# A change to a kernel

A Trainium2 kernel in raw Bass. Each change is traced through the code before it is run; then its result is given, and at the end why.

## The inputs

From the reference program:

~~~python
D_MODEL = 1024
BATCH = 1
SEQ = 512
DEPTH = 2
N_MIXERS = 2
N_DN_LAYERS = (DEPTH + 1) // 2
N_MLA_LAYERS = DEPTH // 2
DN_NK = 8
DN_NV = 16
DN_DK = 128
DN_DV = 128
DN_K_DIM = DN_NK * DN_DK
DN_V_DIM = DN_NV * DN_DV
DN_CONV_CH = 2 * DN_K_DIM + DN_V_DIM
DN_IN = DN_CONV_CH + DN_V_DIM + 4 * DN_NV
DN_CONV_W = 5
DN_CONV_PAD = DN_CONV_W // 2
DN_CHUNK = 64
MLA_H = 8
MLA_NOPE = 128
MLA_ROPE = 64
MLA_V = 128
MLA_QR = 384
MLA_KVR = 256
MLA_IN = MLA_QR + MLA_KVR + MLA_ROPE
MLA_ROPE_THETA = 10000.0
MLA_QBLOCK = 128
N_EXPERTS = 16
N_GROUPS = 4
EXPERTS_PER_GROUP = N_EXPERTS // N_GROUPS
TOP_K = 2
D_FF_EXPERT = 256
DEEPNORM_ALPHA = (2 * DEPTH) ** 0.25
DEEPNORM_BETA = (8 * DEPTH) ** -0.25
LN_EPS = 1e-5
RMS_EPS = 1e-6
kernel_name = "hybrid_deltanet_mla_grouped_moe_deepnorm"
~~~

The reference program's inputs, by name, type and shape:

~~~text
x: float32 [1, 512, 1024]
positions: int32 [1, 512]
dn_w_in: float32 [1, 1024, 6208]
dn_conv_w: float32 [1, 5, 4096]
dn_a_log: float32 [1, 2, 16]
dn_dt_bias: float32 [1, 2, 16]
dn_norm_w: float32 [1, 128]
dn_w_out: float32 [1, 2048, 1024]
mla_w_in: float32 [1, 1024, 704]
mla_q_norm: float32 [1, 384]
mla_w_qb: float32 [1, 384, 1536]
mla_kv_norm: float32 [1, 256]
mla_w_kvb: float32 [1, 256, 2048]
mla_w_out: float32 [1, 1024, 1024]
ln1_g: float32 [2, 1024]
ln1_b: float32 [2, 1024]
ln2_g: float32 [2, 1024]
ln2_b: float32 [2, 1024]
router_w: float32 [1024, 16]
router_bias: float32 [16]
moe_w_gate: float32 [2, 16, 1024, 256]
moe_w_up: float32 [2, 16, 1024, 256]
moe_w_down: float32 [2, 16, 256, 1024]
~~~

## The kernel

This version passes the check below. Parts that the changes do not touch are left out, as marked.

~~~python
from contextlib import ExitStack
import numpy as np
import concourse.bass as bass
from concourse import mybir
ALU = mybir.AluOpType
ACT = mybir.ActivationFunctionType
AX = mybir.AxisListType
F32 = mybir.dt.float32
P = 128
D = 1024
SEQ = 512
TT = SEQ // P
KD = D // P
ALPHA = 4.0 ** 0.25
LN_EPS = 1e-5
RMS_EPS = 1e-6
NK, NV, DH = 8, 16, 128
# ... lines 18 to 22 left out
NEG_EG, EG, BETA, COEF, EGL, GRAW = range(6)
# ... lines 24 to 32 left out
C_BLK = C_ROW + 8 * P
C_UNIT = C_BLK + P
C_SIDE = C_UNIT + 8
# ... lines 36 to 42 stand in the diff
    c[:, C_ID:C_ID + P] = r == q
    c[:, C_ONE:C_ONE + P] = 1.0
    c[:, C_TF:C_TF + P] = r <= q
# ... lines 46 to 52 left out
    i, j = np.arange(4)[:, None], np.arange(4)[None, :]
    c[:, C_JLT:C_JLT + 16] = (j < i).reshape(1, 16)
    c[:, C_BELOW:C_BELOW + 256] = (np.arange(16)[None, :] < np.arange(16)[:, None]).reshape(1, 256)
    c[:, C_NUM:C_NUM + 16] = np.arange(16)[None]
# ... lines 57 to 61 left out
    eight = np.arange(8)[None, :]
    c[:, C_UNIT:C_UNIT + 8] = r % 8 == eight
    c[:, C_SIDE:C_SIDE + 8] = eight > r % 8
# ... lines 65 to 70 stand in the diff
class Uses:
    def __init__(self, names):
        self.at, self.per, self.before, last = {}, {}, {}, {}
        for name, bank in names:
            self.before[name] = last.get(bank)
            last[bank] = name
            self.at[name] = (bank, self.per.get(bank, 0))
            self.per[bank] = self.per.get(bank, 0) + 1
def phase(nc, ctx, prefix="", left=None, behind=()):
# ... lines 80 to 86 left out
    def sem(name):
        made.append(nc.alloc_semaphore(name=prefix + name))
        return made[-1]
# ... lines 90 to 115 left out
    (step, count), = row.ap[1:]
# ... lines 117 to 124 left out
def delta_net(nc, t, dram):
# ... lines 126 to 128 left out
    c, ps, res, xT = t["const"], t["ps"], t["res"], t["xT"]
    ident, ones = c[:, C_ID:C_ID + P], c[:, C_ONE:C_ONE + P]
    tri = [c[:, C_TF:C_TF + P], c[:, C_TB:C_TB + P]]
    after = [c[:, C_SF:C_SF + P], c[:, C_SB:C_SB + P]]
    before = [after[1], after[0]]
    with ExitStack() as ctx:
        def sb(name, shape):
            return ctx.enter_context(nc.sbuf_tensor(name, shape, F32))
        sem = phase(nc, ctx)
# ... lines 138 to 199 left out
        osq_ready, oss_ready, og_ready, oT_ready, y_ready = (sem(n) for n in ("osq_ready", "oss_ready", "og_ready", "oT_ready", "y_ready"))
        tap_ready, first_tap_ready, res_scaled = sem("tap_ready"), sem("first_tap_ready"), sem("res_scaled")
        zeroed, zero_filled = sem("zeroed"), sem("zero_filled")
        rs_ready, kq_rs_ready = sem("rs_ready"), sem("kq_rs_ready")
        rs_added, kq_rs_added = sem("rs_added"), sem("kq_rs_added")
        cols_in, cols_turned, weighted, weights_summed = (sem(n) for n in ("cols_in", "cols_turned", "weighted", "weights_summed"))
        weights = wba[:].rearrange("p k (j e) -> p k j e", e=NE)
        rows = Arrival(nc, t, sb, sem, 0, summed=lambda n: (y_ready, 1 + 8 * (NK - 1) + n + 1))
        zeros = t["gains"][0:CAP, 1, 1]
        earlier = {0: 2, 1: 2, 2: 2, 3: 1, 4: 4, 5: 4, 6: 1, 7: 0}
        base = {b: n + FIRST_HEAD.per.get(b, 0) for b, n in earlier.items()}
        def read_of(name, i):
            h = i + 1
            if name[:-1] in ("tr", "proj", "z", "y", "oT", "end"):
# ... lines 214 to 216 left out
                return {"proj": (conv_ready, h * 4 + n + 1), "z": (zs_ready, i * 2 + n + 1),
                        "y": (y_ready, 1 + (i - 1) * 8 + n + 1), "end": (y_ready, 1 + i * 8 + n + 1), "oT": (oT_ready, 1 + i * 2 + n + 1)}[name[:-1]]
# ... lines 219 to 249 left out
        def merged(which, h, l, tt=None):
# ... lines 251 to 267 left out
        def _(sp):
# ... lines 269 to 298 left out
            sp.dma_start(tapr[0:4 * NK, 1], tap_rows[P:5 * 4 * NK]).then_inc(taps_in, 16)
# ... lines 300 to 302 left out
            sp.dma_start(c[:, C_ROW:], dram["const"][:, C_ROW:]).then_inc(rows_in, 16)
# ... lines 304 to 310 left out
            for rows, n in ((t["slots_x"], BLOCKS), (t["slots_y"][FETCHED * P:], 1)):
                blocks = rows.rearrange("(b p) n -> p b n", p=CAP)
                sp.dma_start(blocks, zeros.rearrange("p (a n) -> p a n", a=1).to_broadcast([CAP, n, D])).then_inc(zero_filled, 16)
            with sp.Fori(1, NK - 1) as n:
# ... lines 315 to 317 left out
            load_z(NK - 1, True)
            sp.wait_ge(zero_filled, 32)
# ... lines 320 to 325 stand in the diff
            sp.wait_ge(kq_ready, NK * 2)
            sp.wait_ge(dec_ready, NK * 2)
            load_gate_up(sp, t, dram, 0, 1)
            sp.wait_ge(qkd_ready, NK * 4)
            load_gate_up(sp, t, dram, 0, 2)
            sp.wait_ge(U_ready, NK * 2 * NL)
            load_down(sp, t, dram, 0, 1)
            sp.wait_ge(zs_ready, NK * 2)
            load_down(sp, t, dram, 0, 0)
            sp.wait_ge(o_step, 1 + NK * 8)
# ... lines 336 to 338 left out
        def _(pe):
# ... lines 340 to 433 left out
            def body(i, uses, with_next):
# ... lines 435 to 546 left out
                def turn_o():
                    banks = [begin(uses, f"oT{h}", i) for h in range(2)]
# ... lines 549 to 566 left out
                else:
                    for k in range(KD):
                        mm = pe.matmul(ps[3][:, 0:4 * NE], ones, wba[:, k], start=k == 0, stop=k == KD - 1)
                    mm.then_inc(weights_summed, 1)
                    turn_o()
                    for n in range(8):
                        for h in range(2):
# ... lines 574 to 584 stand in the diff
            turn_kq(FIRST_HEAD, -1, 0)
            scores(FIRST_HEAD, -1, 0)
            body(0, FIRST, True)
            with pe.Fori(1, NK - 1) as i:
                body(i, MAIN, True)
            body(NK - 1, LAST, False)
        @block.scalar
        def _(act):
# ... lines 593 to 597 left out
            for n in range(8):
# ... lines 599 to 601 left out
                act.copy(xT[:, half * 4:half * 4 + 4, tt * P:(tt + 1) * P], ps[b][:].rearrange("p (k n) -> p k n", k=4)).then_inc(xT_ready, 1)
            act.wait_ge(full[2], 1)
            act.copy(ba.rearrange("p t g -> p (t g)"), ps[2][:, 0:256]).then_inc(ba_ready, 1)
            act.wait_ge(ba_ready, 1)
            act.activation(tmp[:, 0], ba[:, :, 0:32], ACT.Exp, scale=-1.0).then_inc(beta_ready, 1)
# ... lines 607 to 611 left out
            act.activation(tmp[:, 2], tmp[:, 2], ACT.Ln, bias=1.0).then_inc(beta_ready, 1)
# ... lines 613 to 632 left out
            def take_gates(n):
# ... lines 634 to 638 left out
                for d in range(2):
                    ins = act.copy(bc[:, d].rearrange("p (h t) -> p h t", h=2), beta[:, d, 2 * n:2 * n + 2] if isinstance(n, int) else beta[:, d, bass.ds(2 * n, 2)])
# ... lines 641 to 796 left out
        def _(dve):
            links = {"base": 0, "i": 0, "per": 0, "k": 0}
            def step(ins):
                links["k"] += 1
                ins.then_inc(link, 1)
                dve.wait_ge(link, links["base"] + links["i"] * links["per"] + links["k"])
# ... lines 803 to 919 left out
            def body(i, uses, with_next, per):
# ... lines 921 to 954 left out
                        nc.vector.scalar_tensor_tensor(out=t["route_w"][:, layer], in0=total, scalar=-1.0 / D, in1=weights[:, :, 2 * layer], op0=ALU.mult, op1=ALU.add).then_inc(t["route_ready"], 1)
# ... lines 956 to 999 left out
                for st in range(4):
# ... lines 1001 to 1020 left out
                    for d in range(2):
# ... lines 1022 to 1025 left out
                        if st < 3:
                            for h in range(2):
                                if st == 0:
                                    ins = nc.vector.tensor_copy(St[:, d, h], bank[:, 256 + h * P:256 + (h + 1) * P])
                                else:
                                    ins = nc.vector.scalar_tensor_tensor(out=St[:, d, h], in0=St[:, d, h], scalar=gb[:, EGL * TT + tt, d, h:h + 1],
# ... lines 1032 to 1036 left out
                        if st == 0:
                            ins = nc.vector.tensor_copy(flat, bank[:, 0:256])
                        else:
                            ins = nc.vector.tensor_tensor(flat, flat, bank[:, 0:256], ALU.add)
# ... lines 1041 to 1090 left out
class Steps:
    def __init__(self, dve, link):
        self.dve, self.link, self.k = dve, link, 0
    def __call__(self, ins):
        self.k += 1
        ins.then_inc(self.link, 1)
        self.dve.wait_ge(self.link, self.k)
def row_stats(nc, t, n):
    return nc.vector.bn_stats(t["stats"][:, n // 2, n % 2], t["res"][:, n // 2, (n % 2) * 512:(n % 2 + 1) * 512])
NORMS = (("ln1_g", "ln1_b", 0), ("ln2_g", "ln2_b", 0), ("ln1_g", "ln1_b", 1), ("ln2_g", "ln2_b", 1))
def load_rows_of_norm(sp, t, dram, which):
    gain, bias, layer = NORMS[which]
    sp.dma_start(t["gains"][:, which % 2, 0], dram[gain][layer].partition_broadcast(P)).then_inc(t["gain_in"][which], 16)
    sp.dma_start(t["gains"][:, which % 2, 1], dram[bias][layer].partition_broadcast(P)).then_inc(t["gain_in"][which], 16)
class Arrival:
    def __init__(self, nc, t, sb, sem, which, banks=(4, 5, 6), summed=None):
# ... lines 1107 to 1112 stand in the diff
        for half in range(2):
            row_stats(self.nc, self.t, 2 * tt + half).then_inc(self.stats_ready, 1)
        dve.wait_ge(self.stats_ready, 2 * tt + 2)
        self.nc.vector.bn_aggr(self.mv[:, tt], self.t["stats"][:, tt].rearrange("p h s -> p (h s)")).then_inc(self.spread_ready, 1)
        dve.wait_ge(self.spread_ready, tt + 1)
# ... lines 1118 to 1128 stand in the diff
        dve.wait_ge(self.rstd_ready, tt + 1)
        self.nc.vector.scalar_tensor_tensor(out=rows, in0=rows, scalar=self.rstd[:, tt:tt + 1], in1=self.b, op0=ALU.mult, op1=ALU.add).then_inc(self.normed, 1)
    def root(self, pool, tt):
        pool.wait_ge(self.spread_ready, tt + 1)
        rsqrt(self.nc, self.t, pool, self.rstd[:, tt:tt + 1], self.mv[:, tt, 1:2], C_EPS_LN, self.rstd_added, tt + 1).then_inc(self.rstd_ready, 1)
    def on_gpsimd(self, pool):
        for tt in range(TT):
            self.root(pool, tt)
    def turn(self, pe, tt):
        ps, ident = self.t["ps"], self.t["const"][:, C_ID:C_ID + P]
        if not self.summed:
            pe.wait_ge(self.normed, tt + 1)
        for half in range(2):
            n, of = 2 * tt + half, len(self.banks)
            if self.summed:
                pe.wait_ge(*self.summed(n))
            if n >= of:
                pe.wait_ge(self.xT_ready, n - of + 1)
# ... lines 1147 to 1161 stand in the diff
            bank = self.t["ps"][self.banks[n % len(self.banks)]]
            act.wait_ge(self.turned, n + 1)
            act.copy(self.t["xT"][:, half * 4:half * 4 + 4, tt * P:(tt + 1) * P], bank[:].rearrange("p (k n) -> p k n", k=4)).then_inc(self.xT_ready, 1)
# ... lines 1165 to 1170 stand in the diff
    def weigh(self, dve):
        raw = self.t["ps"][7][:, 0:TT * NE].rearrange("p (t e) -> p t e", e=NE)
        dve.wait_ge(self.logits, 1)
        self.nc.vector.tensor_tensor(self.t["gate_exp"][:], raw, self.rstd[:].rearrange("p (t a) -> p t a", a=1).to_broadcast([P, TT, NE]), ALU.mult).then_inc(self.weighed, 1)
        dve.wait_ge(self.weighed, 1)
        shift = self.t["route_c"][:, self.which // 2].rearrange("p (a e) -> p a e", a=1).to_broadcast([P, TT, NE])
        self.nc.vector.tensor_tensor(self.t["gate_exp"][:], self.t["gate_exp"][:], shift, ALU.add).then_inc(self.weighed, 1)
# ... lines 1178 to 1186 left out
class Returned:
    def __init__(self, nc, t, sem, layer):
        self.nc, self.t = nc, t
        self.rows, self.fetched = returned_rows(t), t["fetched"][layer]
        self.added, self.combined, self.met = sem("added"), sem("combined"), sem("met")
# ... lines 1192 to 1195 left out
        for half in range(2):
# ... lines 1197 to 1201 left out
        for half in range(2):
# ... lines 1203 to 1208 left out
    def meet(self, dve, tt):
        for half in range(2):
            part = self.t["res"][:, tt, half * 512:(half + 1) * 512]
            dve.wait_ge(self.combined, 2 * tt + half + 1)
            self.nc.vector.tensor_tensor(part, part, self.t["ps"][2 * tt + half][:], ALU.add).then_inc(self.met, 1)
# ... lines 1214 to 1222 left out
class LastRows(Arrival):
    def spread_sums(self, dve, tt, back):
        for half in range(2):
# ... lines 1226 to 1231 left out
    def apply_sums(self, dve, tt):
        rows, ahead = self.t["res"][:, tt], min(1, TT - 1 - tt)
# ... lines 1234 to 1236 left out
        for half in range(2):
            cols = slice(half * 512, (half + 1) * 512)
            ins = self.nc.vector.scalar_tensor_tensor(out=rows[:, cols], in0=self.t["ps"][2 * tt + half][:], scalar=self.neg[:, tt:tt + 1], in1=self.g[:, cols], op0=ALU.add, op1=ALU.mult)
# ... lines 1240 to 1243 left out
def finish(nc, t, dram, out):
    with ExitStack() as ctx:
        def sb(n, shape):
            return ctx.enter_context(nc.sbuf_tensor(f"last_{n}", shape, F32))
        sem = phase(nc, ctx, "last_", behind=t["left"][2])
        rows, back, stored = LastRows(nc, t, sb, sem, 3), Returned(nc, t, sem, 1), sem("stored")
        block = ctx.enter_context(nc.Block())
        @block.sync
        def _(sp):
            for tt in range(TT):
                sp.wait_ge(rows.normed, tt + 1)
                sp.dma_start(out[0, tt * P:(tt + 1) * P], t["res"][:, tt]).then_inc(stored, 16)
# ... lines 1256 to 1276 left out
NE, FF = 16, 256
EXTRA = 2 * SEQ // (CAP + 1)
BLOCKS = NE + EXTRA
RING = 4
ROW_BUFS = 3
SEATS = 32
PASSES = NE * CAP // P
LATE = 2
# ... lines 1285 to 1290 stand in the diff
LAST_PASS = [max(j for j in range(PASSES) if e in experts_of(j)) for e in range(NE)]
def expert_rows(dram, layer):
    gate, up = (dram[name][layer].rearrange("e (k p a) f -> p e k (a f)", p=P, a=2) for name in ("moe_w_gate", "moe_w_up"))
    return gate, up, dram["moe_w_down"][layer].rearrange("e (k p) n -> p e k n", p=P)
# ... lines 1295 to 1298 left out
def load_gate_up(sp, t, dram, layer, e):
    gate, up, _ = expert_rows(dram, layer)
    sp.dma_start(pair_rows(t["wgu"][:, e, 0]), gate[:, e]).then_inc(t["first_gu"][layer][e], 16)
    sp.dma_start(pair_rows(t["wgu"][:, e, 1]), up[:, e]).then_inc(t["first_gu"][layer][e], 16)
def load_down(sp, t, dram, layer, e):
    sp.dma_start(t["wd"][:, e], expert_rows(dram, layer)[2][:, e]).then_inc(t["first_d"][layer][e], 16)
def mixture(nc, t, dram, which, layer, name):
    c, ps, res, xT = t["const"], t["ps"], t["res"], t["xT"]
    ident = c[:, C_ID:C_ID + P]
    with ExitStack() as ctx:
        def sb(n, shape, dt=F32):
            return ctx.enter_context(nc.sbuf_tensor(f"{name}_{n}", shape, dt))
# ... lines 1311 to 1316 left out
        xgT = sb("xgT", [P, ROW_BUFS, KD, P])
# ... lines 1318 to 1321 left out
        route_and_run(nc, t, dram, which, layer, name, locals())
def route_and_run(nc, t, dram, which, layer, name, m):
    c, ps, res, xT = t["const"], t["ps"], t["res"], t["xT"]
    ident, ones, before = c[:, C_ID:C_ID + P], c[:, C_ONE:C_ONE + P], c[:, C_SB:C_SB + P]
    wgu, wd, x_rows, y_rows, xgT, silu, hid, hidT, upper = (m[n] for n in ("wgu", "wd", "x_rows", "y_rows", "xgT", "silu", "hid", "hidT", "upper"))
    place, gate2, counts, owner = m["place"], m["gate2"], m["counts"], m["owner"]
    slots_x, slots_y = t["slots_x"], t["slots_y"]
    g_dram, u_dram, d_dram = expert_rows(dram, layer)
    with ExitStack() as ctx:
        def sb(n, shape, dt=F32):
# ... lines 1332 to 1337 stand in the diff
        beat, tie = sb("beat", [P, 16, 4, 4]), sb("tie", [P, 16, 4, 4])
        cnt = sb("cnt", [P, 64])
# ... lines 1340 to 1352 left out
        x_block_in, x_rowsT_full, x_rowsT_ready, x_gu_full, x_silu_ready, x_hid_ready, x_hidT_full, x_hidT_ready, x_down_full, x_y_ready = (
            sem(f"x_{n}") for n in ("block_in", "rowsT_full", "rowsT_ready", "gu_full", "silu_ready", "hid_ready", "hidT_full", "hidT_ready", "down_full", "y_ready"))
        link = sem("link")
        chosen_ready, ranked, place_ready, scattered = (sem(n) for n in ("chosen_ready", "ranked", "place_ready", "scattered"))
        gu_in, d_in = [sem(f"gu_in{n}") for n in range(RING)], [sem(f"d_in{n}") for n in range(RING)]
        rows_loaded, stored = [sem(f"rows_loaded{n}") for n in range(ROW_BUFS)], [sem(f"stored{n}") for n in range(ROW_BUFS)]
        rowsT_full, rowsT_ready = sem("rowsT_full"), [sem("rowsT_act"), sem("rowsT_dve")]
        gu_full, silu_ready, hid_ready, hidT_full, hidT_ready = (sem(n) for n in ("gu_full", "silu_ready", "hid_ready", "hidT_full", "hidT_ready"))
        down_full, y_ready = sem("down_full"), [sem("y_act"), sem("y_dve")]
        block = ctx.enter_context(nc.Block(no_gpsimd_drain=True))
# ... lines 1363 to 1430 left out
        def _(pe):
# ... lines 1432 to 1442 left out
            def turn_rows(j):
                r = j % ROW_BUFS
                pe.wait_ge(rows_loaded[r], 16 * (j // ROW_BUFS + (r > 0)))
                for half in range(2):
                    pe.wait_ge(rowsT_ready[half], j)
                for k in range(KD):
                    mm = pe.transpose(ps[k // 4][:, k % 4 * P:(k % 4 + 1) * P], columns(x_rows[:, r], k), ident)
                    if k % 4 == 3:
                        mm.then_inc(rowsT_full, 1)
            def gate_up(j):
                for e in sorted(set(experts_of(j))):
                    if e < RING:
# ... lines 1455 to 1463 stand in the diff
                mm.then_inc(gu_full, 1)
            def turn_hidden(j):
# ... lines 1466 to 1469 left out
            def down(j):
                for e in sorted(set(experts_of(j))):
                    if e < RING:
                        pe.wait_ge(t["first_d"][layer][e], 16)
# ... lines 1474 to 1476 left out
                if j:
                    pe.wait_ge(y_ready[0], j)
                    pe.wait_ge(y_ready[1], j)
# ... lines 1480 to 1514 left out
            with pe.If(many):
                with pe.Fori(0, EXTRA) as n:
# ... lines 1517 to 1534 left out
                    for tt in range(TT):
                        mm = pe.transpose(ps[6][0:CAP, tt * P:(tt + 1) * P], hot[:, tt, 0:CAP], ident)
# ... lines 1537 to 1539 left out
                    for part in range(2 * TT):
                        tt, half = part // 2, part % 2
                        if part >= 2:
                            pe.wait_ge(x_met, n * 8 + part)
                        pe.matmul(ps[6 + half][:], xgT[0:CAP, 1, tt], y_rows[0][0:CAP, half * 512:(half + 1) * 512], start=True, stop=True).then_inc(x_combined, 1)
        @block.scalar
        def _(act):
# ... lines 1547 to 1555 stand in the diff
                    act.wait_ge(hid_ready, j)
                act.activation(silu[:], ps[2][:, 0:FF], ACT.Silu).then_inc(silu_ready, 1)
            def results(j):
                r = j % ROW_BUFS
                act.wait_ge(down_full, j + 1)
                if j >= ROW_BUFS:
                    act.wait_ge(stored[r], j // ROW_BUFS * 16)
                act.copy(y_rows[r][:, 0:512], ps[4][:]).then_inc(y_ready[0], 1)
                if j < FETCHED:
                    act.wait_ge(y_ready[0], j + 1)
                    act.wait_ge(y_ready[1], j + 1)
                    act.dma_start(rows_of(slots_y, j), y_rows[r]).then_inc(stored[r], 16)
            def keep_gates(q):
# ... lines 1569 to 1576 stand in the diff
            rowsT(1)
            load_rows(4)
            activate(1)
            rowsT(2)
            load_rows(5)
            for j in range(1, PASSES):
                if j + 2 < PASSES:
                    rowsT(j + 2)
                    if j + 5 < PASSES:
                        load_rows(j + 5)
                if j in TURN_GATES:
                    keep_gates(TURN_GATES.index(j))
# ... lines 1589 to 1591 left out
            for r in range(ROW_BUFS):
                act.wait_ge(stored[r], 16 * len(range(r, FETCHED, ROW_BUFS)))
            with act.If(many):
                with act.Fori(0, EXTRA) as n:
                    act.wait_ge(x_gu_full, n + 1)
                    act.activation(silu[0:CAP], ps[2][0:CAP, 0:FF], ACT.Silu).then_inc(x_silu_ready, 1)
        @block.vector
        def _(dve):
# ... lines 1600 to 1668 left out
            for n in range(EXTRA):
                ins = nc.vector.tensor_scalar(below[:, n], ends[:], float(n), None, ALU.is_le)
            step(ins)
            step(nc.vector.tensor_reduce(owner_f[:], below[:, 0:EXTRA], AX.X, ALU.add))
            step(nc.vector.tensor_scalar(owner_f[:], owner_f[:], float(NE - 1), None, ALU.min))
            nc.vector.tensor_copy(owner[:], owner_f[0:1])
            nc.vector.tensor_copy(counts[:], ends[0:1, NE - 1:NE]).then_inc(counts_ready, 1)
# ... lines 1676 to 1682 stand in the diff
            def hiddenT(j):
                dve.wait_ge(hidT_full, j + 1)
                nc.vector.tensor_copy(hidT[:].rearrange("p f n -> p (f n)"), ps[3][:, 0:2 * P]).then_inc(hidT_ready, 1)
            def results(j):
                dve.wait_ge(down_full, j + 1)
                if j >= ROW_BUFS:
                    dve.wait_ge(stored[j % ROW_BUFS], j // ROW_BUFS * 16)
                nc.vector.tensor_copy(y_rows[j % ROW_BUFS][:, 512:1024], ps[5][:]).then_inc(y_ready[1], 1)
            def gated_seats(step, seats, n):
                numbers = c[:, C_IOTA:C_IOTA + n].rearrange("p (t n) -> p t n", t=1).to_broadcast([P, TT, n])
# ... lines 1693 to 1698 left out
            def make_gates(q):
                if q:
                    dve.wait_ge(gatesT_full, q)
# ... lines 1702 to 1710 stand in the diff
            rowsT(2)
            for j in range(1, PASSES):
                hiddenT(j)
                if j + 2 < PASSES:
# ... lines 1715 to 1720 stand in the diff
                    dve.wait_ge(fetched[0], 32)
                    for k in range(2):
                        step(nc.vector.scalar_tensor_tensor(out=res[:, 0], in0=returned[k][:, 0], scalar=gate2[:, k, 0:1], in1=res[:, 0], op0=ALU.mult, op1=ALU.add))
                results(j)
            with dve.If(many):
                dve.sem_inc(x_met, 1)
                with dve.Fori(0, EXTRA) as n:
                    made = [0]
                    def x_step(ins):
                        made[0] += 1
                        ins.then_inc(x_gates_step, 1)
                        dve.wait_ge(x_gates_step, n * 5 + made[0])
                    dve.wait_ge(gatesT_full, LATE)
# ... lines 1734 to 1741 stand in the diff
                    dve.wait_ge(x_hidT_full, n + 1)
                    nc.vector.tensor_copy(hidT[:, :, 0:CAP], ps[3][:, 0:2 * CAP].rearrange("p (f n) -> p f n", f=2)).then_inc(x_hidT_ready, 1)
                    dve.wait_ge(x_down_full, n + 1)
                    for half in range(2):
                        ins = nc.vector.tensor_copy(y_rows[0][0:CAP, half * 512:(half + 1) * 512], ps[4 + half][0:CAP])
                    ins.then_inc(x_y_ready, 1)
                    dve.wait_ge(x_gatesT_full, n + 1)
                    nc.vector.tensor_copy(xgT[0:CAP, 1, 0:TT].rearrange("p t n -> p (t n)"), ps[6][0:CAP]).then_inc(x_gatesT_kept, 1)
                    for part in range(2 * TT):
                        tt, half = part // 2, part % 2
                        y = res[:, tt, half * 512:(half + 1) * 512]
                        dve.wait_ge(x_combined, n * 8 + part + 1)
                        nc.vector.tensor_tensor(y, y, ps[6 + half][:], ALU.add).then_inc(x_met, 1)
NH, NOPE, ROPE, QR, KVR = 8, 128, 64, 384, 256
# ... lines 1756 to 1764 left out
def latent_attention(nc, t, dram):
    c, ps, res, xT = t["const"], t["ps"], t["res"], t["xT"]
# ... lines 1767 to 1769 left out
    scale = (NOPE + ROPE) ** -0.5
    with ExitStack() as ctx:
        def sb(n, shape, dt=F32):
            return ctx.enter_context(nc.sbuf_tensor(f"mla_{n}", shape, dt))
        sem = phase(nc, ctx, "mla_", left=t["left"][1])
# ... lines 1775 to 1795 left out
        qr_all = pT.rearrange("p t n -> p (t n)").rearrange("p (h t n) -> p h t n", h=NH, t=TT)
        rts = [p[:, 2 * n:2 * n + 2].rearrange("p t n -> p (t n)").rearrange("p (a h f) -> p a h f", a=4, h=NH) for n in range(2)]
# ... lines 1798 to 1803 left out
        ss_ready, rs_ready, rs_added = sem("ss_ready"), sem("rs_ready"), sem("rs_added")
        rows_in, back = Arrival(nc, t, sb, sem, 1, banks=(0, 1)), Returned(nc, t, sem, 0)
        wqr_in, qr_full, qr_ready, qrT_full, qrT_kept, qrT_ready, kv_ready, nb_ready, p_ready, oT_ready, y_ready = (
            sem(n) for n in ("wqr_in", "qr_full", "qr_ready", "qrT_full", "qrT_kept", "qrT_ready", "kv_ready", "nb_ready", "p_ready", "oT_ready", "y_ready"))
        pT_ready = [sem("pT_ready_act"), sem("pT_ready_dve")]
        rows = Arrival(nc, t, sb, sem, 2, summed=lambda n: (y_ready, 1 + 8 * (NH - 1) + n + 1))
        block = ctx.enter_context(nc.Block())
        def nth(uses, name, i):
            b, k = uses.at[name]
            if uses is HEAD0:
                return b, k
            k += HEAD0.per.get(b, 0)
            return b, (k if uses is FIRST else k + FIRST.per[b] + (i - 1) * MAIN.per[b])
        def read_of(name, i):
# ... lines 1818 to 1823 left out
            if name[0] == "y":
                return y_ready, 1 + 8 * (i - 1) + n + 1
# ... lines 1826 to 1876 left out
        def _(pe):
# ... lines 1878 to 1956 left out
            def body(i, uses):
# ... lines 1958 to 1960 left out
                for pair in ((0, 1), (2, 3)):
                    banks = [begin(f"S{n}") for n in pair]
# ... lines 1963 to 2004 left out
            with pe.Fori(1, NH - 1) as i:
                body(i, MAIN)
            body(NH - 1, LAST)
            pe.wait_ge(wo_in, NH * 16)
            pe.wait_ge(oT_ready, NH)
            for n in range(8):
                tt, half = n // 2, n % 2
                if n >= 4:
                    pe.wait_ge(y_ready, 1 + 8 * (NH - 1) + n - 3)
                else:
                    pe.wait_ge(pT_ready[n % 2], 2 * NH)
# ... lines 2016 to 2026 stand in the diff
            for tt in range(TT):
                rows_in.root(pool, tt)
            for n, part in enumerate((slice(TT, 2 * TT), slice(0, TT))):
                pool.wait_ge(ss_ready, n + 1)
                rsqrt(nc, t, pool, rs[:, part], ss[:, part], C_ZERO, rs_added, n + 1).then_inc(rs_ready, 1)
# ... lines 2032 to 2034 left out
        def _(act):
# ... lines 2036 to 2038 left out
            def keep_queries(tt):
# ... lines 2040 to 2042 left out
                for k in range(KQ_):
                    ins = act.mul(cqT[:, k, tt * P:(tt + 1) * P], ps[2 + tt][:, k * P:(k + 1) * P], qw[:, k:k + 1])
                ins.then_inc(cqT_ready, 1)
            rows_in.take(act, 0)
            for tt in range(TT):
# ... lines 2048 to 2054 left out
                for half in range(2):
                    ins = act.copy(h[:, tt, half * 352:(half + 1) * 352], ps[(2 * tt + half + 2) % 8][:, 0:352])
# ... lines 2057 to 2067 left out
            for pair in range(2):
                act.wait_ge(ckvT_full, pair + 1)
                bank = ps[pair][:].rearrange("p (t k n) -> p k t n", t=2, k=KKV)
                for k in range(KKV):
                    ins = act.mul(ckvT[:, k, 2 * pair * P:2 * (pair + 1) * P].rearrange("p (t n) -> p t n", t=2), bank[:, k], kvw[:, k:k + 1])
# ... lines 2073 to 2108 left out
        def _(dve):
            state = {"base": 0, "i": 0, "per": 0, "k": 0}
            def step(ins):
                state["k"] += 1
                ins.then_inc(link, 1)
                dve.wait_ge(link, state["base"] + state["i"] * state["per"] + state["k"])
# ... lines 2115 to 2204 left out
            for n in range(8):
                dve.wait_ge(full[n % 4], nth(LAST, f"T{n % 4}", NH - 1)[1] + 2 + n // 4)
                dve.wait_ge(y_ready, 1 + 8 * (NH - 1))
                add_output(NH - 1, n, n % 4)
                if n % 2:
                    dve.wait_ge(y_ready, 1 + 8 * (NH - 1) + n + 1)
# ... lines 2211 to 2216 left out
def program(nc, dram, out):
    with ExitStack() as ctx:
        t = {
            "const": ctx.enter_context(nc.sbuf_tensor("masks", [P, C_ALL], F32)),
            "res": ctx.enter_context(nc.sbuf_tensor("res", [P, TT, D], F32)),
            "xT": ctx.enter_context(nc.sbuf_tensor("xT", [P, KD, SEQ], F32)),
            "ps": [ctx.enter_context(nc.psum_tensor(f"bank{b}", [P, 512], F32)) for b in range(8)],
            "slots_x": nc.dram_tensor("slots_x", (BLOCKS * CAP, D), F32, kind="Internal").ap(),
            "slots_y": nc.dram_tensor("slots_y", (FETCHED * P + CAP, D), F32, kind="Internal").ap(),
            "left": ([], [], []),
            "stats": ctx.enter_context(nc.sbuf_tensor("stats", [P, TT, 2, 6], F32)),
            "mla_w_loaded": ctx.enter_context(nc.semaphore("mla_w_loaded")),
            "gains": ctx.enter_context(nc.sbuf_tensor("gains", [P, 2, 2, D], F32)),
            "route_w": ctx.enter_context(nc.sbuf_tensor("route_w", [P, 2, KD, NE], F32)),
            "route_c": ctx.enter_context(nc.sbuf_tensor("route_c", [P, 2, NE], F32)),
            "route_ready": ctx.enter_context(nc.semaphore("route_ready")),
            "router_b": ctx.enter_context(nc.sbuf_tensor("router_b_sb", [P, NE], F32)),
            "gain_in": [ctx.enter_context(nc.semaphore(f"gain_in_{n}")) for n in range(4)],
            "wgu": ctx.enter_context(nc.sbuf_tensor("wgu", [P, RING, 2, KD, FF], F32)),
# ... lines 2236 to 2241 stand in the diff
            "fetched": [[ctx.enter_context(nc.semaphore(f"fetched_{l}{n}")) for n in range(TT)] for l in range(2)],
            "place": ctx.enter_context(nc.sbuf_tensor("place", [P, 2, TT], mybir.dt.uint32)),
            "gate2": ctx.enter_context(nc.sbuf_tensor("gate2", [P, 2, TT], F32)),
            "gate_exp": ctx.enter_context(nc.sbuf_tensor("gate_exp", [P, TT, NE], F32)),
            "router_in": ctx.enter_context(nc.semaphore("router_in")),
            "x_in": [ctx.enter_context(nc.semaphore(f"x_in_{n}")) for n in range(TT)],
        }
        t["router_w"] = t["route_w"][:, 0]
        width = QR + KVR + ROPE
        t["mla_w_in"] = t["wgu"][:, 1:3].rearrange("p r a k f -> p (r a k f)")[:, 0:KD * width].rearrange("p (k n) -> p k n", k=KD)
# ... lines 2252 to 2265 left out
    dram = {name: nc.dram_tensor(name, a.shape, mybir.dt.from_np(a.dtype), kind="ExternalInput").ap() for name, a in arrays.items()}
# ... lines 2267 to 2269 left out
~~~

## The check

Each version is built for the chip and then run in the instruction-level simulator with its race detector on. The run must end, and the outputs must be finite and agree with the reference within bounds. A version can fail by a data race, a semaphore race, a deadlock, NaN or inf, wrong values, a read of memory that it has not written, or a refusal by the build. The simulator fills memory that was never written with NaN and refuses most reads of bytes that still belong to an earlier tile.

## Change 1, to the kernel above

~~~diff
--- before.py
+++ after.py
@@ -36,7 +36,8 @@
 C_SEAT = C_SIDE + 16
 CAP = 96
 C_IOTA = C_SEAT + P
-C_ALL = C_IOTA + P
+C_SUM = C_IOTA + P
+C_ALL = C_SUM + 16
 def constants():
     c = np.zeros((P, C_ALL), np.float32)
     r, q = np.arange(P)[:, None], np.arange(P)[None, :]
@@ -65,6 +66,8 @@
     c[:, C_SIDE + 8:C_SIDE + 16] = eight < r % 8
     c[:, C_SEAT:C_SEAT + P] = 1.0 + np.arange(P)[None, :] % CAP
     c[:, C_IOTA:C_IOTA + P] = np.arange(P)[None, :]
+    for g in range(4):
+        c[:, C_SUM:C_SUM + 16] += r == 32 * g + 16 * (g == 3) + np.arange(16)[None, :]
     inv = (1.0 / (10000.0 ** (np.arange(0, 64, 2, dtype=np.float32) / np.float32(64)))).astype(np.float32)
     c[:, C_FREQ:C_FREQ + 32] = inv[None]
     return c
@@ -320,6 +323,7 @@
             load_rows_of_norm(sp, t, dram, 1)
             for j, (name, layer) in enumerate((("ln1_g", 0), ("ln1_b", 0), ("ln1_g", 1), ("ln1_b", 1))):
                 sp.dma_start(cols[j * KD:(j + 1) * KD], dram[name][layer].rearrange("(k p) -> k p", p=P)).then_inc(cols_in, 16)
+                sp.dma_start(t["gain_cols"][:, layer, j % 2].rearrange("p (c a) -> p c a", a=2), dram[name][layer].rearrange("(c p a) -> p c a", p=P, a=2)).then_inc(t["gain_cols_in"], 16)
             sp.wait_ge(conv_ready, NK * 4)
             load_gate_up(sp, t, dram, 0, 0)
             sp.wait_ge(v_ready, NK * 2)
@@ -574,11 +578,16 @@
                             project_out(uses, "end", i, i, n, h)
                         if n in (3, 5, 7):
                             rows.turn(pe, n // 2 - 1)
+                        if n == 7:
+                            rows.route_sum(pe, 0)
                         if n in (5, 7):
-                            rows.route(pe, n // 2 - 2)
+                            rows.route_parts(pe, n // 2 - 2)
                     rows.turn(pe, TT - 1)
-                    rows.route(pe, TT - 2)
-                    rows.route(pe, TT - 1)
+                    rows.route_sum(pe, 1)
+                    for tt in (2, 3):
+                        rows.route_parts(pe, tt)
+                    for tt in (2, 3):
+                        rows.route_sum(pe, tt)
             pe.wait_ge(taps_kept, 1)
             pe.wait_ge(dve_sums, 1)
             prepare(FIRST_HEAD, -1, 0)
@@ -1107,6 +1116,8 @@
         self.nc, self.t, self.which, self.banks, self.summed = nc, t, which, banks, summed
         self.g, self.b = t["gains"][:, which % 2, 0], t["gains"][:, which % 2, 1]
         self.mv, self.rstd, self.neg = sb(f"row_mv{which}", [P, TT, 2]), sb(f"row_rstd{which}", [P, TT]), sb(f"row_neg{which}", [P, TT])
+        if summed:
+            self.parted, self.kept = sem(f"parted{which}"), sem(f"kept{which}")
         self.stats_ready, self.spread_ready, self.rstd_added, self.rstd_ready, self.centred, self.normed, self.turned, self.xT_ready, self.logits, self.weighed = (
             sem(f"{n}{which}") for n in ("stats_ready", "spread_ready", "rstd_added", "rstd_ready", "centred", "normed", "turned", "xT_ready_again", "logits", "weighed"))
     def spread(self, dve, tt):
@@ -1118,11 +1129,15 @@
         self.nc.vector.tensor_scalar(self.neg[:, tt:tt + 1], self.mv[:, tt, 0:1], -1.0, None, ALU.mult).then_inc(self.centred, 1)
     def apply(self, dve, tt, ahead=1):
         rows = self.t["res"][:, tt]
+        if self.summed:
+            dve.wait_ge(self.turned, 2 * tt + 2)
+            dve.wait_ge(self.centred, tt + 1)
+            dve.wait_ge(self.rstd_ready, tt + 1)
+            self.nc.vector.tensor_scalar(rows, rows, self.neg[:, tt:tt + 1], self.rstd[:, tt:tt + 1], ALU.add, ALU.mult).then_inc(self.normed, 1)
+            return
         if tt == 0:
             dve.wait_ge(self.t["gain_in"][self.which], 32)
         ahead = min(ahead, TT - 1 - tt)
-        if self.summed:
-            dve.wait_ge(self.turned, 2 * tt + 2)
         dve.wait_ge(self.centred, 2 * tt + 1 + ahead)
         self.nc.vector.scalar_tensor_tensor(out=rows, in0=rows, scalar=self.neg[:, tt:tt + 1], in1=self.g, op0=ALU.add, op1=ALU.mult).then_inc(self.centred, 1)
         dve.wait_ge(self.centred, 2 * tt + 2 + ahead)
@@ -1147,15 +1162,28 @@
             for k in range(4):
                 mm = pe.transpose(ps[self.banks[n % of]][:, k * P:(k + 1) * P], self.t["res"][:, tt, (half * 4 + k) * P:(half * 4 + k + 1) * P], ident)
             mm.then_inc(self.turned, 1)
-    def route(self, pe, tt):
+    def part(self, tt):
+        return self.t["ps"][7][:, (1 + tt % 3) * P:(2 + tt % 3) * P]
+    def route_parts(self, pe, tt):
         if tt == 0:
             pe.wait_ge(self.t["route_ready"], 3)
+        if tt >= 3:
+            pe.wait_ge(self.kept, tt - 2)
         for k in range(KD):
-            if k % 4 == 0:
+            n = k % 4
+            if n == 0:
                 pe.wait_ge(self.xT_ready, 2 * tt + 1 + k // 4)
-            mm = pe.matmul(self.t["ps"][7][:, tt * NE:(tt + 1) * NE], self.t["xT"][:, k, tt * P:(tt + 1) * P], self.t["route_w"][:, self.which // 2, k], start=k == 0, stop=k == KD - 1)
+            two = self.t["route_w"][:, self.which // 2, k - (n == 3):k - (n == 3) + 2].rearrange("p k e -> p (k e)")
+            mm = pe.matmul(self.part(tt)[32 * n:32 * n + 32], two, self.t["xT"][:, k, tt * P:(tt + 1) * P], start=k < 4, stop=k >= 4)
+        mm.then_inc(self.parted, 1)
+    def route_sum(self, pe, tt):
+        pe.wait_ge(self.kept, tt + 1)
+        mm = pe.matmul(self.t["ps"][7][:, tt * NE:(tt + 1) * NE], self.t["xT"][:, 0, tt * P:(tt + 1) * P], self.t["const"][:, C_SUM:C_SUM + 16], start=True, stop=True)
         if tt == TT - 1:
             mm.then_inc(self.logits, 1)
+    def keep(self, act, tt):
+        act.wait_ge(self.parted, tt + 1)
+        act.copy(self.t["xT"][:, 0, tt * P:(tt + 1) * P], self.part(tt)).then_inc(self.kept, 1)
     def take(self, act, tt):
         for half in range(2):
             n = 2 * tt + half
@@ -1165,6 +1193,9 @@
     def on_scalar(self, act):
         for tt in range(TT):
             self.take(act, tt)
+            if tt:
+                self.keep(act, tt - 1)
+        self.keep(act, TT - 1)
         act.wait_ge(self.weighed, 2)
         logits = self.t["gate_exp"][:].rearrange("p t e -> p (t e)")
         act.activation(logits, logits, ACT.Exp, scale=-1.0)
@@ -1285,6 +1316,7 @@
 FETCHED = PASSES - LATE
 SPARE = (NE - 1) % RING
 MAKE_GATES, TURN_GATES = (2, 4), (3, 5)
+SCALE_ROWS = (1, 3, 5)
 WHOLE = 12582912.0
 def experts_of(j):
     return [(j * (P // SEATS) + n) * SEATS // CAP for n in range(P // SEATS)]
@@ -1332,6 +1364,8 @@
             return ctx.enter_context(nc.sbuf_tensor(f"{name}_{n}", shape, dt))
         sem = phase(nc, ctx, name + "_", left=t["left"][which])
         rb, decay = t["router_b"], t["gate_exp"]
+        gain, shift = (t["gains"][:, which % 2, n] for n in range(2))
+        gain_k, shift_k = ([t["gain_cols"][:, layer, n, k:k + 1] for k in range(KD)] for n in range(2))
         s, sel, w = (sb(n, [P, TT, NE]) for n in ("s", "sel", "w"))
         counted = sb("counted", [P, TT + 1, NE])
         chosen = counted[:, 0:TT]
@@ -1455,9 +1489,9 @@
                         pe.wait_ge(t["first_gu"][layer][e], 32)
                     else:
                         pe.wait_ge(gu_in[e % RING], e // RING * 32)
-                for half in range(2):
-                    pe.wait_ge(rowsT_ready[half], j + 1)
                 for k in range(KD):
+                    if k % 4 == 0:
+                        pe.wait_ge(rowsT_ready[k // 4], j + 1)
                     for n, e in enumerate(experts_of(j)):
                         seats = slice(n * SEATS, (n + 1) * SEATS)
                         mm = pe.matmul(ps[2][seats].rearrange("p (a f) -> p a f", a=2), xgT[:, j % ROW_BUFS, k, seats], wgu[:, e % RING, :, k], start=k == 0, stop=k == KD - 1)
@@ -1547,9 +1581,13 @@
             def load_rows(j):
                 act.wait_ge(rowsT_full, 2 * (j - ROW_BUFS) + 2)
                 act.dma_start(x_rows[:, j % ROW_BUFS], rows_of(slots_x, j)).then_inc(rows_loaded[j % ROW_BUFS], 16)
-            def rowsT(j):
-                act.wait_ge(rowsT_full, 2 * j + 1)
-                act.copy(xgT[:, j % ROW_BUFS, 0:4].rearrange("p k n -> p (k n)"), ps[0][:]).then_inc(rowsT_ready[0], 1)
+            def rowsT(j, half=0):
+                if j == 0 and half == 0:
+                    act.wait_ge(t["gain_cols_in"], 64)
+                act.wait_ge(rowsT_full, 2 * j + 1 + half)
+                for k in range(4 * half, 4 * half + 4):
+                    ins = act.activation(xgT[:, j % ROW_BUFS, k], ps[half][:, k % 4 * P:(k % 4 + 1) * P], ACT.Identity, bias=shift_k[k], scale=gain_k[k])
+                ins.then_inc(rowsT_ready[half], 1)
             def activate(j):
                 act.wait_ge(gu_full, j + 1)
                 if j:
@@ -1569,8 +1607,7 @@
                 act.wait_ge(gatesT_full, q + 1)
                 act.copy(late_gates(t, q), ps[6 + q][:]).then_inc(gatesT_kept, 1)
             rowsT(0)
-            act.wait_ge(rowsT_full, 2)
-            act.copy(xgT[:, 0, 4:8].rearrange("p k n -> p (k n)"), ps[1][:]).then_inc(rowsT_ready[1], 1)
+            rowsT(0, 1)
             activate(0)
             many = crowded(act)
             results(0)
@@ -1676,7 +1713,15 @@
             many = crowded(dve)
             def rowsT(j):
                 dve.wait_ge(rowsT_full, 2 * j + 2)
-                nc.vector.tensor_copy(xgT[:, j % ROW_BUFS, 4:8].rearrange("p k n -> p (k n)"), ps[1][:]).then_inc(rowsT_ready[1], 1)
+                for k in range(4, KD):
+                    ins = nc.vector.tensor_scalar(xgT[:, j % ROW_BUFS, k], ps[1][:, k % 4 * P:(k % 4 + 1) * P], gain_k[k], shift_k[k], ALU.mult, ALU.add)
+                ins.then_inc(rowsT_ready[1], 1)
+            def residual(tt):
+                if tt == 0:
+                    dve.wait_ge(scattered, 16 * 2 * TT)
+                    dve.wait_ge(t["gain_in"][which], 32)
+                step(nc.vector.scalar_tensor_tensor(out=res[:, tt], in0=res[:, tt], scalar=ALPHA, in1=gain, op0=ALU.mult, op1=ALU.mult))
+                step(nc.vector.scalar_tensor_tensor(out=res[:, tt], in0=shift, scalar=ALPHA, in1=res[:, tt], op0=ALU.mult, op1=ALU.add))
             def hidden(j):
                 dve.wait_ge(silu_ready, j + 1)
                 nc.vector.tensor_tensor(hid[:], silu[:], ps[2][:, FF:2 * FF], ALU.mult).then_inc(hid_ready, 1)
@@ -1702,9 +1747,7 @@
                 gated_seats(step, seat_late[:, q], P).then_inc(gates_made, 1)
             hidden(0)
             hiddenT(0)
-            dve.wait_ge(scattered, 16 * 2 * TT)
-            for tt in range(TT):
-                nc.vector.tensor_scalar(res[:, tt], res[:, tt], ALPHA, None, ALU.mult)
+            residual(0)
             results(0)
             rowsT(1)
             hidden(1)
@@ -1715,6 +1758,8 @@
                     rowsT(j + 2)
                 if j in MAKE_GATES:
                     make_gates(MAKE_GATES.index(j))
+                if j in SCALE_ROWS:
+                    residual(1 + SCALE_ROWS.index(j))
                 if j + 1 < PASSES:
                     hidden(j + 1)
                 else:
@@ -1734,8 +1779,8 @@
                     gated_seats(x_step, seat_extra, CAP).then_inc(x_gates, 1)
                     x_step(nc.vector.tensor_scalar(seat_extra[:], seat_extra[:], float(CAP), None, ALU.subtract))
                     dve.wait_ge(x_rowsT_full, n + 1)
-                    for half in range(2):
-                        ins = nc.vector.tensor_copy(xgT[:, 0, half * 4:half * 4 + 4, 0:CAP], ps[half][:, 0:4 * CAP].rearrange("p (k n) -> p k n", k=4))
+                    for k in range(KD):
+                        ins = nc.vector.tensor_scalar(xgT[:, 0, k, 0:CAP], ps[k // 4][:, k % 4 * CAP:(k % 4 + 1) * CAP], gain_k[k], shift_k[k], ALU.mult, ALU.add)
                     ins.then_inc(x_rowsT_ready, 1)
                     dve.wait_ge(x_silu_ready, n + 1)
                     nc.vector.tensor_tensor(hid[0:CAP], silu[0:CAP], ps[2][0:CAP, FF:2 * FF], ALU.mult).then_inc(x_hid_ready, 1)
@@ -2016,11 +2061,16 @@
                 pe.matmul(ps[n % 4][:], oT[:, tt * P:(tt + 1) * P], wo[:, half * 512:(half + 1) * 512], start=True, stop=True).then_inc(full[n % 4], 1)
                 if n in (3, 5, 7):
                     rows.turn(pe, n // 2 - 1)
+                if n == 7:
+                    rows.route_sum(pe, 0)
                 if n in (5, 7):
-                    rows.route(pe, n // 2 - 2)
+                    rows.route_parts(pe, n // 2 - 2)
             rows.turn(pe, TT - 1)
-            rows.route(pe, TT - 2)
-            rows.route(pe, TT - 1)
+            rows.route_sum(pe, 1)
+            for tt in (2, 3):
+                rows.route_parts(pe, tt)
+            for tt in (2, 3):
+                rows.route_sum(pe, tt)
         @block.gpsimd
         def _(pool):
             back.fetch(TT - 1)
@@ -2236,6 +2286,8 @@
             "wd": ctx.enter_context(nc.sbuf_tensor("wd", [P, RING, 2, D], F32)),
             "first_gu": [[ctx.enter_context(nc.semaphore(f"first_gu_{l}{r}")) for r in range(RING)] for l in range(2)],
             "first_d": [[ctx.enter_context(nc.semaphore(f"first_d_{l}{r}")) for r in range(RING)] for l in range(2)],
+            "gain_cols": ctx.enter_context(nc.sbuf_tensor("gain_cols", [P, 2, 2, KD], F32)),
+            "gain_cols_in": ctx.enter_context(nc.semaphore("gain_cols_in")),
             "gate_rows": nc.dram_tensor("gate_rows", (2 * NV, SEQ), F32, kind="Internal").ap(),
             "late": ctx.enter_context(nc.sbuf_tensor("late", [P, LATE * (D + SEQ)], F32)),
             "fetch": ctx.enter_context(nc.sbuf_tensor("fetch", [P, 2, TT], mybir.dt.uint32)),
~~~

### Trace

1. Hunks in order.
- Constants: C_SUM, 16 columns after C_IOTA, with a selection matrix.
- `sp` in `delta_net`: four DMAs into `gain_cols`, semaphore `gain_cols_in`.
- PE tail of `delta_net`: `route` becomes `route_parts`/`route_sum`.
- `Arrival`: new `parted`, `kept`; `apply` drops gain and bias when `summed`; `part`, `keep`; bank 7 columns 128 to 511; `xT[:, 0]` reused.
- `on_scalar`: `keep` interleaved with `take`.
- Mixture: `SCALE_ROWS`, `gain`, `shift`, `gain_k`, `shift_k`; the `gate_up` wait is split by half; ACT and DVE `rowsT` apply gain and bias; `residual(tt)` replaces the ALPHA multiply; the crowded path likewise.
- MLA tail: the same PE order. `program`: `gain_cols` [P,2,2,8] and one semaphore.

2. Does C_SUM pick the right rows? For k%4 = n < 3, `two` holds W_k and W_{k+1}, so W_k's logits land on partitions 32n to 32n+15. For n = 3 the slice is k-1:k+1 (k=3: 2:4, k=7: 6:8), so W_k's logits land on 112 to 127. The matrix has `r == 32 * g + 16 * (g == 3) + arange(16)`: rows 0, 32, 64 and 112 onward. They match. All 128 partitions are written, so `keep` copies no unwritten value and the other 64 rows are multiplied by 0.

3. Accumulation: `start=k < 4, stop=k >= 4`. k=0 clears bank 7 × quadrant 0, k=4 adds there; k=3 and k=7 do so at partitions 96 to 127. A zero region is bank × quadrant, so the four open groups are independent. A later start clears bits over finished logits in columns 0 to 63, but bits only; the Trainium skill's PSUM page says data stays. No unfinished group spans two `route_parts` calls or a `route_sum`.

4. Legality: the stationary operand is [128,32], the moving operand [128,128], and output starts at 0/32/64/96, as `gate_up` already does with `seats`. `route_sum`: [128,128] and [128,16] give 128 tokens × 16. Legal.

5. Is C_SUM loaded? `c[:, C_ROW:]` is loaded by one DMA and C_SUM lies beyond C_ROW. PE's own wait on `rows_in` is in left-out lines; the read comes after the last head, long after the rows are needed.

6. Do PE and ACT deadlock in the tail? PE: turn(1), parts(0) needs xT_ready 2 from take(0). ACT: take(1), then keep(0) on parted 1. PE at n=7: turn(2) needs xT_ready up to 3, sum(0) needs kept 1, parts(1) needs xT_ready 4. ACT: take(2) on turned 6, keep(1) on parted 2. PE: turn(3) needs xT_ready 5, sum(1) needs kept 2, parts(2) needs 6, parts(3) needs 8 and kept 1. ACT: take(3), keep(2), keep(3). PE: sum(2) on kept 3, sum(3) on kept 4, then `logits`. Every wait is fed.

7. Does `keep` overwrite xT still being read? It writes `xT[:, 0, tt]` after parted tt+1, which sits on the last matmul of that tt; matmuls complete in program order, so all eight reads are over. Part slots: tt=3 reuses slot 0 and waits `kept` ≥ 1. Byte ranges are ordered.

8. Does bank 7 collide? keep(0) is closed before parts(1) by sum(0)'s kept 1; keep(1) before parts(2) by kept 2. keep(2) is different: ACT reads columns 384 to 511 after parted 3, while PE goes straight to parts(3), writing columns 128 to 255 of the same bank with only kept ≥ 1 required. On silicon this is a PE write beside a ScalarE read in one bank × quadrant, which the skill's PSUM page calls `PSUM_COLLISION`. The bytes are disjoint. Whether the detector judges by bank or by bytes the printed lines do not settle. This stays open as a real risk, in both layers.

9. Wider bank 7 footprint: old `route` wrote columns 0 to 63, new parts write up to 511. Earlier readers of the bank are in left-out lines; PE has by then waited on `y_ready` of the last head through `turn(1)`, a point past that head's other work.

10. `apply` when summed: `centred` is now incremented only in `spread`, once per tt, and the wait is tt+1. The value is (res + neg)·rstd. The removed wait on `gain_in` goes with the gain; `residual(0)` now waits `gain_in[which]` ≥ 32. `turned` 2tt+2 is kept, so in-place writing follows PE's reads.

11. Feature order: the gate weights use `(k p a)` with a=2, and gain_cols uses `(c p a) -> p c a` into `(c a)`, so index 2c+a. `columns(x_rows, k)` must select the same stride-2 features to match these weights. Layer and `j % 2` give ln1 gain and bias, which are norms 0 and 2.

12. Who orders the gain_cols reads? ACT waits 64, all four DMAs at full count. DVE's first use, `rowsT(1)`, waits `rowsT_full` ≥ 4; PE's `turn_rows(1)` waited `rowsT_ready[0]` ≥ 1, which follows ACT's wait. The crowded path is later still. Ordered.

13. `rowsT(0, 1)` waits rowsT_full 2 and raises rowsT_ready[1] to 1, as the removed pair did. `gate_up` waits half 0 at k=0 and half 1 at k=4; the matching chunks are 0 to 3 and 4 to 7. `turn_rows(j+1)` still waits both halves before rewriting banks 0 and 1.

14. Values: ACT gives gain·x + shift per feature partition, DVE mult then add. Residual: (res·ALPHA)·gain, then shift·ALPHA + res, each under `step`. residual(0) waits for `scattered` ≥ 16·8 = 128; tiles 1, 2, 3 come at j = 1, 3, 5, before the last pass adds into `res[:, 0]` and before the crowded adds. Zero-filled seats now give finite nonzero expert rows; unused seats are not fetched, and late passes give them zero gate columns.

15. Do gains survive? `gains[:, which % 2]` is now read until j=5 of the mixture. A load of norm 2 during mixture 0 would race; where that load stands is in left-out lines. The norm 1 load in `delta_net` targets the other slot.

16. Space: 64 B for C_SUM and 128 B for gain_cols per partition, small. Semaphores grow by three at a time.

17. Weighing: arithmetic, counts and feed order close. The riskiest new access is parts(3) beside keep(2) in bank 7; disjoint column slots and `pe.wait_ge(self.kept, tt - 2)` close it by bytes, not by bank. If the version fails, that conflict or a gain reload would be met as a race. The forecast is a pass, with B the alternative.

Verdict before the run: it passes the check (chance of passing: 66 in 100).

### Result

The version failed with a data race.

~~~text
PsumBankConflict: PSUM bank conflict (core 0): Activation READ(bank7) and the earlier PE WRITE(bank7) both use PSUM bank 7, partitions 0-31, and nothing orders them: the earlier instruction is PE instruction #2445 and engine Activation is only synchronized with PE instructions through #2444.
Prior Instruction I-1886 :  PE Matmult wait:S[xT_ready_again0]>=7 out=[dt.float32@bank7_set+128:[[512, 32], [1, 128]]] in=[dt.float32@xT_set+384:[[4096, 128], [1, 128]], dt.float32@route_w_set:[[256, 128], [1, 32]]] start_tensor_calc=True stop_tensor_calc=False tile_size=(128, 32) tile_position=(0, 0) 
Current Instruction I-2471 : ACT TensorCopy wait:S[parted0]>=3 out=[dt.float32@xT_set+256:[[4096, 128], [1, 128]]] in=[dt.float32@bank7_set+384:[[512, 128], [1, 128]]]  update:S[kept0]++1
~~~

## Trying a fix

Step 8 found it: Activation's READ is `keep(2)` (`parted0` >= 3, bank7+384); PE #2445 opens `route_parts(3)` (`xT_ready_again0` >= 7, bank7+128). `route_sum(2)` beside `keep(3)` is the same slip. Both tails need `route_sum(tt)`'s `kept` wait before further bank 7 writes.

~~~diff
--- before.py
+++ after.py
@@ -587,5 +587,4 @@
                     for tt in (2, 3):
                         rows.route_parts(pe, tt)
-                    for tt in (2, 3):
                         rows.route_sum(pe, tt)
             pe.wait_ge(taps_kept, 1)
@@ -2070,5 +2069,4 @@
             for tt in (2, 3):
                 rows.route_parts(pe, tt)
-            for tt in (2, 3):
                 rows.route_sum(pe, tt)
         @block.gpsimd
~~~

PE now waits for `kept` 3 before `route_parts(3)` and `kept` 4 before `route_sum(3)`, so no bank 7 write runs beside a `keep`. ACT can feed both waits, since `turn(pe, TT - 1)` precedes them; no count or space changes. The remaining risk is a fault hidden behind this one, chiefly a left-out load of norm 2 into `gains` while mixture 0 still reads slot 0. A pass is more likely. Chance of passing: 77 in 100.

The patched version passed the check.

The run confirms the order in both tails and shows no second fault; no left-out load of norm 2 raced with mixture 0. The patched version was not run on a chip. It is a cure: `keep(2)` and `keep(3)` each end before PE's next bank 7 write. The price is the overlap of `keep(2)` with `route_parts(3)`. The wait `pe.wait_ge(self.kept, tt - 2)` adds nothing in either version: it asks only for `kept` ≥ 1, which `route_sum(pe, 0)` has already waited for.

## Why change 1 failed

A kernel must guard PSUM by bank × quadrant, not by bytes: the Trainium skill's PSUM page states it. Before the change `route` wrote bank 7 too, but no `keep` read it between groups.

A chip would be harmed if the accesses overlap: mostly wrong reads even at disjoint columns. Overlap is likely, because `take(3)` releases `route_parts(3)` and precedes `keep(2)` on Activation.

The trace in hindsight. Step 8 reached the exact pair, then wrote that "Whether the detector judges by bank or by bytes the printed lines do not settle". The check's list of failures indeed does not say how the detector judges PSUM, but the PSUM page says to guard by bank × quadrant. Step 17 then accepted the `kept` wait in `route_parts` as closing the access "by bytes, not by bank", although bytes were the wrong test. PE had waited for at most `kept` ≥ 2, in `route_sum(pe, 1)`, where 3 was needed, so the missing order followed from the printed lines.

Step 6 listed "sum(2) on kept 3" for feeding only, and step 8 never tested it for conflict. In the failing version `route_sum(pe, 2)` may write columns 32 to 47 of bank 7 while `keep(3)` reads it. This second unordered pair is not in the message. The patched version closes it too, because `route_sum(pe, 2)` is issued before `route_parts(pe, 3)` and matmuls complete in program order, so it is over before `keep(3)` can start.

To carry over. When a change makes ScalarE copy partial results out of a PSUM bank that TensorE keeps filling, check for each copy that every TensorE write to that bank and quadrant either is over before the copy starts or waits for the copy to end; disjoint columns close nothing.
